# Normalised-activation transposes and hi/lo split before the up-projection, and weight prefetch with fixed SP order in the down-projection

A Trainium2 kernel in Tile, reviewed for correctness before it was run.

## The reference

~~~python
import math
import jax
import jax.numpy as jnp
from jax import lax
import numpy as np
D_MODEL = 1024
BATCH = 1
SEQ = 512
DEPTH = 1
SSM_WIDTH = 512
SSM_GROUP = 16
SSM_GROUPS = SSM_WIDTH // SSM_GROUP
SSM_STATE = 64
NSA_HEADS = 8
NSA_KV_HEADS = 2
NSA_REP = NSA_HEADS // NSA_KV_HEADS
HEAD_DIM = 64
NSA_WIDTH = NSA_HEADS * HEAD_DIM
KV_WIDTH = NSA_KV_HEADS * HEAD_DIM
CMP_BLOCK = 32
CMP_STRIDE = 16
CMP_HIDDEN = 128
SEL_BLOCK = 64
N_SELECT = 16
WINDOW = 512
Q_BLOCK = 128
N_BRANCH = 2
D_FF = 2816
CONV_WIDTH = 3
PLE_DIM = 256
EPS = 1e-6
NEG = -1e30
FORCE_BONUS = 100.0
OFF_SSM = 0
OFF_Q = OFF_SSM + SSM_WIDTH
OFF_KV = OFF_Q + NSA_WIDTH
OFF_NSA_GATE = OFF_KV + 6 * KV_WIDTH
OFF_MERGE = OFF_NSA_GATE + 3 * NSA_HEADS
IN_WIDTH = OFF_MERGE + N_BRANCH * D_MODEL
kernel_name = 'hybrid_s5_nsa_convffn_ple'
def rmsnorm(x, g):
    xf = x.astype(jnp.float32)
    y = xf * lax.rsqrt(jnp.mean(xf * xf, axis=-1, keepdims=True) + EPS)
    return (y * g.astype(jnp.float32)).astype(x.dtype)
def s5_mixer(u, a_re, a_im, log_dt, b_re, b_im, c_re, c_im, d_skip, w_glu):
    f32 = jnp.float32
    bsz, t, _ = u.shape
    uf = u.astype(f32)
    ug = uf.reshape(bsz, t, SSM_GROUPS, SSM_GROUP)
    lam = lax.complex(jnp.minimum(a_re.astype(f32), -1e-4), a_im.astype(f32))
    dt = jnp.exp(log_dt.astype(f32))[:, None]
    a_bar = jnp.exp(lam * dt)
    b_bar = lax.complex(b_re.astype(f32), b_im.astype(f32)) * ((a_bar - 1.0) / lam)[:, :, None]
    bu = lax.complex(jnp.einsum('btgc,gpc->btgp', ug, jnp.real(b_bar)),
                     jnp.einsum('btgc,gpc->btgp', ug, jnp.imag(b_bar)))
    a_seq = jnp.broadcast_to(a_bar, bu.shape)
    def combine(left, right):
        a_l, b_l = left
        a_r, b_r = right
        return a_r * a_l, a_r * b_l + b_r
    _, states = lax.associative_scan(combine, (a_seq, bu), axis=1)
    y = (jnp.einsum('gcp,btgp->btgc', c_re.astype(f32), jnp.real(states))
         - jnp.einsum('gcp,btgp->btgc', c_im.astype(f32), jnp.imag(states)))
    y = y.reshape(bsz, t, SSM_WIDTH) + d_skip.astype(f32) * uf
    y = jax.nn.gelu(y)
    y = y * jax.nn.sigmoid(y @ w_glu.astype(f32))
    return y.astype(u.dtype)
def compress_blocks(k, pe, w1, w2):
    bsz, g, t, dh = k.shape
    ch = k.reshape(bsz, g, t // CMP_STRIDE, CMP_STRIDE, dh)
    blocks = jnp.concatenate([ch[:, :, :-1], ch[:, :, 1:]], axis=3) + pe
    flat = blocks.reshape(bsz, g, blocks.shape[2], CMP_BLOCK * dh)
    return jax.nn.gelu(flat @ w1) @ w2
def nsa_mixer(q, kv, gate_logits, pe_k, pe_v, wk1, wk2, wv1, wv2):
    f32 = jnp.float32
    bsz, t, _ = q.shape
    G, R, dh = NSA_KV_HEADS, NSA_REP, HEAD_DIM
    nb = t // Q_BLOCK
    n_cmp = t // CMP_STRIDE - 1
    n_slc = t // SEL_BLOCK
    n_sel = min(N_SELECT, n_slc)
    qh = (q * (dh ** -0.5)).reshape(bsz, t, G, R, dh).transpose(0, 2, 3, 1, 4)
    kvh = kv.reshape(bsz, t, 6, G, dh).transpose(2, 0, 3, 1, 4)
    k_cmp, v_cmp, k_sel, v_sel, k_win, v_win = kvh[0], kvh[1], kvh[2], kvh[3], kvh[4], kvh[5]
    pos = jnp.arange(t)
    kc = compress_blocks(k_cmp, pe_k, wk1, wk2)
    vc = compress_blocks(v_cmp, pe_v, wv1, wv2)
    cmp_end = jnp.arange(n_cmp) * CMP_STRIDE + CMP_BLOCK - 1
    cmask = cmp_end[None, :] <= pos[:, None]
    s = jnp.einsum('bgrtd,bgnd->bgrtn', qh, kc).astype(f32)
    p_cmp = jnp.where(cmask, jax.nn.softmax(jnp.where(cmask, s, NEG), axis=-1), 0.0)
    o_cmp = jnp.einsum('bgrtn,bgnd->bgrtd', p_cmp.astype(vc.dtype), vc)
    starts = np.arange(n_cmp) * CMP_STRIDE
    sel_starts = np.arange(n_slc) * SEL_BLOCK
    overlap = jnp.asarray(((starts[:, None] < sel_starts[None, :] + SEL_BLOCK)
                           & (starts[:, None] + CMP_BLOCK > sel_starts[None, :])).astype(np.float32))
    imp = jnp.einsum('bgrtn,nj->bgtj', p_cmp, overlap)
    cur = pos // SEL_BLOCK
    blk = jnp.arange(n_slc)
    valid = blk[None, :] <= cur[:, None]
    forced = (blk[None, :] == 0) | (blk[None, :] == cur[:, None]) | (blk[None, :] == cur[:, None] - 1)
    score = jnp.where(valid, imp, -1.0) + jnp.where(forced, FORCE_BONUS, 0.0)
    _, sel_idx = lax.top_k(score, n_sel)
    n_keys = n_sel * SEL_BLOCK
    bi = jnp.arange(bsz)[:, None, None]
    gi = jnp.arange(G)[None, :, None]
    offs = jnp.arange(SEL_BLOCK)
    def sel_block(args):
        qb, ib, tb = args
        tok = (ib[..., None] * SEL_BLOCK + offs).reshape(bsz, G, Q_BLOCK * n_keys)
        kg = k_sel[bi, gi, tok].reshape(bsz, G, Q_BLOCK, n_keys, dh)
        vg = v_sel[bi, gi, tok].reshape(bsz, G, Q_BLOCK, n_keys, dh)
        m = tok.reshape(bsz, G, Q_BLOCK, n_keys) <= tb[None, None, :, None]
        sb = jnp.einsum('bgrqd,bgqkd->bgrqk', qb, kg).astype(f32)
        pb = jax.nn.softmax(jnp.where(m[:, :, None], sb, NEG), axis=-1)
        return jnp.einsum('bgrqk,bgqkd->bgrqd', pb.astype(vg.dtype), vg)
    q_blocks = qh.reshape(bsz, G, R, nb, Q_BLOCK, dh).transpose(3, 0, 1, 2, 4, 5)
    i_blocks = sel_idx.reshape(bsz, G, nb, Q_BLOCK, n_sel).transpose(2, 0, 1, 3, 4)
    t_blocks = pos.reshape(nb, Q_BLOCK)
    o_sel = lax.map(sel_block, (q_blocks, i_blocks, t_blocks))
    o_sel = o_sel.transpose(1, 2, 3, 0, 4, 5).reshape(bsz, G, R, t, dh)
    nw = WINDOW // Q_BLOCK
    def band(z):
        zb = jnp.pad(z.reshape(bsz, G, nb, Q_BLOCK, dh), ((0, 0), (0, 0), (nw, 0), (0, 0), (0, 0)))
        return jnp.concatenate([zb[:, :, j:j + nb] for j in range(nw + 1)], axis=3)
    kw = band(k_win)
    vw = band(v_win)
    kpos = ((jnp.arange(nb)[:, None] - nw) * Q_BLOCK + jnp.arange((nw + 1) * Q_BLOCK)[None, :])[:, None, :]
    qpos = t_blocks[:, :, None]
    wmask = (kpos >= 0) & (kpos <= qpos) & (qpos - kpos < WINDOW)
    qw = qh.reshape(bsz, G, R, nb, Q_BLOCK, dh)
    sw = jnp.einsum('bgrnqd,bgnkd->bgrnqk', qw, kw).astype(f32)
    pw = jax.nn.softmax(jnp.where(wmask, sw, NEG), axis=-1)
    o_win = jnp.einsum('bgrnqk,bgnkd->bgrnqd', pw.astype(vw.dtype), vw).reshape(bsz, G, R, t, dh)
    gates = jax.nn.sigmoid(gate_logits.astype(f32)).reshape(bsz, t, 3, G, R).transpose(2, 0, 3, 4, 1)[..., None]
    o = gates[0] * o_cmp + gates[1] * o_sel + gates[2] * o_win
    return o.transpose(0, 3, 1, 2, 4).reshape(bsz, t, NSA_WIDTH).astype(q.dtype)
def conv_ffn(x, w_up, conv_w, conv_b, w_down):
    hid = x @ w_up
    hid = lax.conv_general_dilated(hid, conv_w[:, None, :], window_strides=(1,),
                                   padding=[(CONV_WIDTH - 1, 0)],
                                   dimension_numbers=('NWC', 'WIO', 'NWC'),
                                   feature_group_count=hid.shape[-1]) + conv_b
    a, b = jnp.split(hid, 2, axis=-1)
    return (jax.nn.gelu(a) * b) @ w_down
def setup_inputs(seed: int = 0) -> dict:
    key = jax.random.key(seed)
    ks = jax.random.split(key, 40)
    f32 = jnp.float32
    L = DEPTH
    G, P, C = SSM_GROUPS, SSM_STATE, SSM_GROUP
    def nrm(k, shape, scale):
        return jax.random.normal(k, shape, f32) * scale
    return {
        'x': nrm(ks[0], (BATCH, SEQ, D_MODEL), 1.0),
        'p': nrm(ks[1], (DEPTH, BATCH, SEQ, PLE_DIM), 1.0),
        'g_mix': 1.0 + nrm(ks[2], (L, D_MODEL), 0.02),
        'w_in': nrm(ks[3], (L, D_MODEL, IN_WIDTH), D_MODEL ** -0.5),
        'ssm_a_re': -0.5 + nrm(ks[4], (L, G, P), 0.01),
        'ssm_a_im': math.pi * jnp.arange(P, dtype=f32) + nrm(ks[5], (L, G, P), 0.01),
        'ssm_log_dt': jax.random.uniform(ks[6], (L, G), f32, math.log(1e-3), math.log(1e-1)),
        'ssm_b_re': nrm(ks[7], (L, G, P, C), (2 * C) ** -0.5),
        'ssm_b_im': nrm(ks[8], (L, G, P, C), (2 * C) ** -0.5),
        'ssm_c_re': nrm(ks[9], (L, G, C, P), P ** -0.5),
        'ssm_c_im': nrm(ks[10], (L, G, C, P), P ** -0.5),
        'ssm_d': nrm(ks[11], (L, SSM_WIDTH), 1.0),
        'ssm_w_glu': nrm(ks[12], (L, SSM_WIDTH, SSM_WIDTH), SSM_WIDTH ** -0.5),
        'cmp_pe_k': nrm(ks[13], (L, CMP_BLOCK, HEAD_DIM), 0.02),
        'cmp_pe_v': nrm(ks[14], (L, CMP_BLOCK, HEAD_DIM), 0.02),
        'cmp_wk1': nrm(ks[15], (L, CMP_BLOCK * HEAD_DIM, CMP_HIDDEN), (CMP_BLOCK * HEAD_DIM) ** -0.5),
        'cmp_wk2': nrm(ks[16], (L, CMP_HIDDEN, HEAD_DIM), CMP_HIDDEN ** -0.5),
        'cmp_wv1': nrm(ks[17], (L, CMP_BLOCK * HEAD_DIM, CMP_HIDDEN), (CMP_BLOCK * HEAD_DIM) ** -0.5),
        'cmp_wv2': nrm(ks[18], (L, CMP_HIDDEN, HEAD_DIM), CMP_HIDDEN ** -0.5),
        'w_br_ssm': nrm(ks[19], (L, SSM_WIDTH, D_MODEL), SSM_WIDTH ** -0.5),
        'w_br_nsa': nrm(ks[20], (L, NSA_WIDTH, D_MODEL), NSA_WIDTH ** -0.5),
        'w_out': nrm(ks[21], (L, D_MODEL, D_MODEL), D_MODEL ** -0.5),
        'g_ffn': 1.0 + nrm(ks[22], (L, D_MODEL), 0.02),
        'w_up': nrm(ks[23], (L, D_MODEL, 2 * D_FF), D_MODEL ** -0.5),
        'conv_w': nrm(ks[24], (L, CONV_WIDTH, 2 * D_FF), CONV_WIDTH ** -0.5),
        'conv_b': nrm(ks[25], (L, 2 * D_FF), 0.01),
        'w_down': nrm(ks[26], (L, D_FF, D_MODEL), D_FF ** -0.5),
        'g_ple': 1.0 + nrm(ks[27], (L, D_MODEL), 0.02),
        'w_ple_gate': nrm(ks[28], (L, D_MODEL, D_MODEL), D_MODEL ** -0.5),
        'w_ple_proj': nrm(ks[29], (L, PLE_DIM, D_MODEL), PLE_DIM ** -0.5),
        'g_final': 1.0 + nrm(ks[30], (D_MODEL,), 0.02),
    }
def reference(x, p, g_mix, w_in, ssm_a_re, ssm_a_im, ssm_log_dt, ssm_b_re, ssm_b_im, ssm_c_re, ssm_c_im,
              ssm_d, ssm_w_glu, cmp_pe_k, cmp_pe_v, cmp_wk1, cmp_wk2, cmp_wv1, cmp_wv2, w_br_ssm, w_br_nsa,
              w_out, g_ffn, w_up, conv_w, conv_b, w_down, g_ple, w_ple_gate, w_ple_proj, g_final):
    h = x
    for i in range(DEPTH):
        n1 = rmsnorm(h, g_mix[i])
        z = n1 @ w_in[i]
        y_ssm = s5_mixer(z[..., OFF_SSM:OFF_Q], ssm_a_re[i], ssm_a_im[i], ssm_log_dt[i], ssm_b_re[i], ssm_b_im[i],
                         ssm_c_re[i], ssm_c_im[i], ssm_d[i], ssm_w_glu[i])
        y_nsa = nsa_mixer(z[..., OFF_Q:OFF_KV], z[..., OFF_KV:OFF_NSA_GATE], z[..., OFF_NSA_GATE:OFF_MERGE],
                          cmp_pe_k[i], cmp_pe_v[i], cmp_wk1[i], cmp_wk2[i], cmp_wv1[i], cmp_wv2[i])
        merge = jax.nn.sigmoid(z[..., OFF_MERGE:].astype(jnp.float32))
        mixed = merge[..., :D_MODEL] * (y_ssm @ w_br_ssm[i]) + merge[..., D_MODEL:] * (y_nsa @ w_br_nsa[i])
        h = h + mixed.astype(h.dtype) @ w_out[i]
        h = h + conv_ffn(rmsnorm(h, g_ffn[i]), w_up[i], conv_w[i], conv_b[i], w_down[i])
        gate = jax.nn.sigmoid(rmsnorm(h, g_ple[i]) @ w_ple_gate[i])
        h = h + gate * (p[i] @ w_ple_proj[i])
    return rmsnorm(h, g_final)
_drawn_inputs = setup_inputs
def setup_inputs(seed=0):
    import zlib
    import numpy as np
    out = dict(_drawn_inputs(seed))
    spreads = {}
    factors = {'g_mix': 8.0,
     'ssm_a_re': 200.0,
     'ssm_a_im': 77.128,
     'ssm_log_dt': 73.752,
     'ssm_b_re': 141.032,
     'ssm_b_im': 138.44,
     'ssm_c_re': 135.68,
     'ssm_c_im': 138.744,
     'cmp_pe_k': 8.0,
     'cmp_pe_v': 40.803,
     'g_ffn': 3.9,
     'conv_b': 7.834,
     'g_ple': 200.0,
     'g_final': 21.102}
    for name, (base, spread) in spreads.items():
        noise = np.random.default_rng([zlib.crc32(name.encode()), seed]).standard_normal(out[name].shape)
        drawn = base * np.exp(spread * noise) if base else spread * noise
        out[name] = jnp.asarray(drawn.astype(out[name].dtype))
    for name, factor in factors.items():
        out[name] = (out[name] * factor).astype(out[name].dtype)
    return out
~~~

## The kernel before

This version passed the check below.

Parts that the change does not touch are left out, as marked.

~~~python
import math
from contextlib import nullcontext, ExitStack
import concourse.bass as bass
import concourse.tile as tile
from concourse import mybir
from concourse._compat import with_exitstack
from concourse.masks import make_identity
F32 = mybir.dt.float32
F32R = mybir.dt.float32r
I32 = mybir.dt.int32
AF = mybir.ActivationFunctionType
ALU = mybir.AluOpType
AX = mybir.AxisListType
PSUM = bass.MemoryType.PSUM
MUL, ADD, SUB = ALU.mult, ALU.add, ALU.subtract
P = 128
T = 512
NQ = T // P
D = 1024
KD = D // P
H = 8
HD = 64
NCMP = 32
SSMW = 512
NPAIR = 16
L = 4
NCH = T // L
HC = NCH // 2
DFF = 2816
NF = DFF // P
PLE = 256
INW = 29 * P
OFF_Q = 512
OFF_KV = 1024
OFF_M = 13 * P
EPS = 1e-6
NEG = -1e30
MAGIC = 12582912.0
@with_exitstack
def hybrid_kernel(ctx: ExitStack, tc: tile.TileContext, A, out):
    nc = tc.nc
    V, G, S, PE = nc.vector, nc.gpsimd, nc.scalar, nc.tensor
# ... lines 43 to 47 left out
    def ts(o, a, s1, s2=None, op0=MUL, op1=None, e=V):
        if op1 is None:
            e.tensor_scalar(o, a, s1, None, op0=op0)
        else:
            e.tensor_scalar(o, a, s1, s2, op0=op0, op1=op1)
    def stt(o, a, s, b, op0, op1, e=V):
        e.scalar_tensor_tensor(o, a, s, b, op0=op0, op1=op1)
    gtmp = {}
    def stg(o, a, s, b, op0, op1):
        k = len(o.shape) > 2
        if k not in gtmp:
            gtmp[k] = pP.tile([P, 8, NPAIR] if k else [P, NPAIR], F32, name=f"gt{k}")
        ts(gtmp[k], a, s, None, op0, None, G)
        tt(o, gtmp[k], b, op1, G)
    def copy(o, a):
        S.activation(o, a, AF.Copy)
    def split(hi, lo, src, e=V):
        copy(hi, src)
        tt(lo, src, hi, SUB, e)
# ... lines 67 to 70 left out
    def pool(name, bufs=1, side=None, space=None):
# ... lines 72 to 76 left out
        return tc.tile_pool(**kw)
# ... lines 78 to 81 left out
    BANKS = {"acc": 2, "s": 2, "t": 2, "o": 2}
    def bank(tag, name):
        return psp.tile([P, 512], F32, tag=tag, name=name, bufs=BANKS[tag])
    def slot(p, tag, shape, dt, name):
        return p.tile(shape, dt, tag=tag, name=name, bufs=1)
    pud = ctx.enter_context(pool("bounce", space=bass.MemoryType.DRAM))
    ident = cp.tile([P, P], F32, name="ident")
    make_identity(nc, ident)
    def small(tag, n=1, bufs=4):
        return cp.tile([P, n], F32, name=tag, tag=tag, bufs=bufs)
    STEP_B = (math.sqrt(D) / 2) ** (1 / 3)
    STEP_A = (STEP_B * 3 / 8) ** (1 / 5)
    FIRST = float(0x5F3759DF - 2 ** 31 + round(math.log2(STEP_A) * 2 ** 23))
# ... lines 95 to 110 left out
    def gvec(name, p):
        g = p.tile([P, D], F32, name="g_" + name)
# ... lines 113 to 122 left out
    def norm(dst, src):
        ss = small("ss", 2)
        for i, x in enumerate(halves(src)):
            S.activation(pw.tile([P, 512], F32, name="sq", tag="mg"), x, AF.Square, accum_out=ss[:, i:i + 1])
        scaled(halves(dst), halves(src), rstd_of(ss[:, 0:1], ss[:, 1:2]))
    def to_t(xs, qt, gain, dst, banks=range(4), tags="tttt"):
        n, w = 4 // len(xs), len(xs) * P
        for b in banks:
# ... lines 131 to 146 left out
    def wraw(name, ld, row0, c0, kt, c, raw=None):
        if raw is None:
            raw = pw.tile([P, kt * c], F32, name="wr", tag="wr", bufs=3)
# ... lines 150 to 153 left out
    def wload(name, ld, row0, c0, kt, c, e=V, keep=None, raw=None):
        if raw is None:
            raw = wraw(name, ld, row0, c0, kt, c)
        if keep is None:
            hi = pw.tile([P, kt * c], F32R, name="wh", tag="wh").rearrange("p (k c) -> p k c", k=kt)
            lo = pw.tile([P, kt * c], F32R, name="wl", tag="wl").rearrange("p (k c) -> p k c", k=kt)
# ... lines 160 to 177 left out
    PR, PI = (pS.tile([P, NPAIR, 5], F32, name=n) for n in ("PR", "PI"))
    rho4 = pS.tile([P, NPAIR], F32, name="rho4")
    RC = [pS.tile([P, NPAIR], F32, name=f"RC{i}") for i in range(2)]
    COS, SIN = (pS.tile([P, 8, NPAIR], F32, name=n) for n in ("COS", "SIN"))
    bb = pS.tile([P, 2, NPAIR, 16], F32, name="bb")
    CT = pS.tile([P, 2, NPAIR, 16], F32, name="CT")
    CX = {1: [pS.tile([P, 4, 5, 2, 16], F32, name=f"CX{i}1") for i in range(2)]}
    cols = cp.tile([P, NCOLS], F32, name="cols")
# ... lines 186 to 189 left out
    bcraw = pP.tile([P, 4, NPAIR, 16], F32, name="bcraw")
# ... lines 191 to 194 left out
    rows = [wv0[:, 1].rearrange("p a b -> p (a b)"), *(px.tile([P, D], F32, name=f"row{qt}") for qt in range(1, NQ))]
    root = px.tile([P, P], F32, name="root")
    ts(root, ident, math.sqrt(D), None, MUL, None, G)
    heat = px.tile([P, P], F32, name="heat")
    V.memset(heat, 1.0)
    expo = px.tile([P, 1], F32, name="expo")
# ... lines 201 to 209 left out
    pjd = pud.tile([2, NQ, P, 512], F32, name="pjd")
# ... lines 211 to 221 left out
    VV = slot(pa, "v8", [P, NQ, 2, 2, 2, HD], F32R, "VV")
    WV = slot(pa, "kv", [P, 2, KD, 280], F32R, "WV")
    gates = pa.tile([P, NQ, 24], F32, name="gates")
    VCOLS = ((0, P, wv0[:, 0]), (P, P + 24, slot(py, "t8", [P, KD, P + 24], F32, "wv1")))
# ... lines 226 to 261 left out
    rbp, rx = {}, {}
    def rooted(qt):
        r = rx[qt] = small("rx")
        ts(r, ss4[:, qt:qt + 1], D * EPS, None, ADD, None, G)
# ... lines 266 to 286 left out
    def u_split(ct, part):
        if not part:
            uw.append([pw.tile([P, KD * P], F32R, name=n, tag=n).rearrange("p (k c) -> p k c", k=KD)
# ... lines 290 to 294 left out
    def st(name, shape=(P, NPAIR), dt=F32, tag=None):
        return pP.tile(list(shape), dt, name=name, tag=tag or name)
# ... lines 297 to 487 left out
    ud = pud.tile([4, P, L, NCH], F32, name="ud")
    Uc = slot(pS, "Uc", [P, NPAIR, NCH], F32, "Uc")
    for ct in range(4):
        un = pw.tile([P, L, NCH], F32, name="un", tag="mg")
# ... lines 492 to 497 left out
    QT = slot(cp, "h16", [P, 4, 2, T], F32R, "QT")
# ... lines 499 to 510 left out
    MS = [1.0] + [float(L << i) for i in range(7)]
# ... lines 512 to 585 left out
    FL = slot(pa, "ptc", [P, 2, 16, 2, NCMP], F32, "FL")
# ... lines 587 to 602 left out
    MID = HC // 2
# ... lines 604 to 619 left out
    with tc.issue_after(tab_at):
        maskb = pa.tile([P, T], F32, name="maskb")
# ... lines 622 to 624 left out
        maskc = pa.tile([P, NQ, NCMP], F32, name="maskc")
# ... lines 626 to 628 left out
        rowok = pa.tile([P, 1], F32, name="rowok")
# ... lines 630 to 632 left out
        blk = pa.tile([P, 4], F32, name="blk")
# ... lines 634 to 636 left out
    ZZ = [[pS.tile([P, 4, L, 2, 16], F32, name=f"Z{i}{b}") for i in range(2)] for b in range(2)]
    CX[0] = [pS.tile([P, 4, 5, 2, 16], F32, name=f"CX{i}0") for i in range(2)]
# ... lines 639 to 647 left out
    def mt4(tag, n=NCH, bufs=1):
        return pM.tile([P, 4, n], F32, name=tag, tag=tag, bufs=bufs)
    SR = [pM.tile([P, 4, NCH + 1], F32, name=f"sr{i}") for i in range(2)]
# ... lines 651 to 653 left out
    PZ = [pM.tile([P, NPAIR // 2, 2, L], F32, name=f"PZ{i}") for i in range(2)]
# ... lines 655 to 659 left out
    PZ = [t.rearrange("p a b j -> p (a b) j") for t in PZ]
    def ssm_quarter(q):
# ... lines 662 to 666 left out
        def powers(dsts, n, m, p0, p1, b0, b1, ops, e, late):
# ... lines 668 to 670 left out
            for dst, x, y, op in zip(dsts, (c0, c1), (c1, c0), ops):
                u, v = (pM.tile([P, 4, n, 16], F32, name=f"{m}{i}", tag=f"{m}{i}") for i in range(2))
# ... lines 673 to 681 left out
        WB = []
# ... lines 683 to 699 left out
        def mh(tag):
            return pM.tile([P, 2, 4, HC], F32, name=tag, tag=tag, bufs=2)
# ... lines 702 to 721 left out
        dec = pM.tile([P, 4, HC], F32, name="dec", tag="dec")
# ... lines 723 to 725 left out
        for h in range(2):
            if h:
                c4 = [pM.tile([P, 4], F32, name=f"c4{i}", tag=f"c4{i}") for i in range(4)]
# ... lines 729 to 745 left out
        un = pM.tile([P, T], F32, name="un", tag="un")
# ... lines 747 to 758 left out
    W2 = pa.tile([P, 3, HD], F32, name="W2")
    for x, n in enumerate(("cmp_wk2", "cmp_wk2", "cmp_wv2")):
        nc.sync.dma_start(W2[:, x], dr(n, 0, [[HD, P], [1, HD]]))
    KK = slot(pa, "kv", [P, 2, 2, T], F32R, "KK")
    KC = pa.tile([P, 2, 2, 64], F32R, name="KC")
# ... lines 764 to 785 left out
    def compress(i):
        hps = bank("acc", "hps")
        for c in range(2):
            if c == len(w1s[i]):
                w1s[i].append(w1load("cmp_wv1", 1, pw.tile([P, 8, P], F32, name="w1", tag="wr", bufs=3)))
# ... lines 791 to 794 left out
        hT = pw.tile([P, P], F32, name="hT", tag="mg")
# ... lines 796 to 813 left out
        VC = slot(pa, "v4", [P, 2, 4, 2, HD], F32R, "VC")
        hid = pw.tile([P, 2, 4, NCMP], F32, name="hidv", tag="mg")
        V.tensor_copy(hid, h1.rearrange("p (g n) -> p g n", g=2)[:, :, None].to_broadcast([P, 2, 4, NCMP]))
        for g in range(2):
            PE.matmul(kps[:, 64 * g:64 * g + 64], hid[:, g].rearrange("p r n -> p (r n)"), W2[:, 2],
                      start=True, stop=True)
            vc = pw.tile([P, 4, HD], F32, name="vc", tag="mg")
# ... lines 821 to 840 left out
    for q in range(4):
# ... lines 842 to 851 left out
        elif q == 2:
            VC = compress(1)
# ... lines 854 to 857 left out
    PTC = slot(pa, "ptc", [P, 2, 2, T], F32R, "PTC")
    def compressed(qt):
# ... lines 860 to 864 left out
        sc = pw.tile([P, H, NCMP], F32, name="cmps", tag="mg")
# ... lines 866 to 882 left out
    def compressed_t(qt, sc):
        pc = bank("t", "pct")
        for g in range(2):
            PE.transpose(pc[:, g * P:(g + 1) * P], sc[:, 4 * g:4 * g + 4].rearrange("p h n -> p (h n)"), ident)
        qs_ = slice(qt * P, (qt + 1) * P)
        split(PTC[:, 0, :, qs_], PTC[:, 1, :, qs_], pc[:, 0:256].rearrange("p (g t) -> p g t", g=2))
    po = sY.enter_context(pool("att_out", 1, "right"))
# ... lines 890 to 893 left out
    for k in range(3):
        y_split(k)
    ys_at = last(mybir.EngineType.Activation)
    scs = {}
    for dt_ in range(4):
# ... lines 899 to 904 left out
    for hc in range(2):
        hi, lo = wload("ssm_w_glu", SSMW, 0, hc * 256, 4, 256, V)
        if hc == 0:
            compressed_t(NQ - 1, scs[NQ - 1])
        for cc in range(2):
            c = 2 * hc + cc
            ps = bank(either(), "glu")
            for k in range(4):
                mm3(ps, hi[:, k, cc * P:(cc + 1) * P], lo[:, k, cc * P:(cc + 1) * P], ys[0][:, k], ys[1][:, k],
                    k == 0, k == 3)
            yg = pw.tile([P, T], F32, name="yg", tag="mg")
            S.activation(ps, ps, AF.Tanh, scale=0.5)
            stt(yg.rearrange("p (c j) -> p j c", j=L), ps.rearrange("p (j c) -> p j c", j=L), 1.0, yT[:, c], ADD, MUL)
            split(y2[:, 0, c], y2[:, 1, c], yg)
    oT = slot(py, "y8", [P, 4, T], F32, "oT")
# ... lines 920 to 922 left out
    class Unit:
# ... lines 924 to 927 left out
        def queries(self, prev):
            if self.br:
                self.QQ = prev.QQ
            else:
                self.QQ = pt.tile([P, 2, T], F32R, name="QQ", tag="QQ")
# ... lines 933 to 947 left out
        def softmax(self, qt, ps):
            w = P * (qt + 1)
            pp = self.pr[qt] = pt.tile([P, w], F32, name=f"pr{qt}", tag=f"pr{qt}", bufs=2 if qt == 2 else 3)
            nb, su = small("nb", 1, 8), small("su", 1, 8)
            V.tensor_tensor_reduce(out=pp, in0=ps, in1=maskb[:, T - w:], scale=-(HD ** -0.5), scalar=3e38,
                                   op0=ADD, op1=ALU.min, accum_out=nb)
            S.activation(pp, pp, AF.Exp, bias=nb, scale=-1.0, accum_out=su)
            V.reciprocal(su, su)
            c = 8 * (self.br + 1) + self.h
            ts(pp, pp, su, gates[:, qt, c:c + 1], MUL, MUL, G)
        def transposed(self, kt):
            w = T - kt * P
            ps = bank("t", "ptp")
            for qt in range(kt, NQ):
                PE.transpose(ps[:, (qt - kt) * P:(qt - kt + 1) * P],
                             self.pr[qt][:, kt * P:(kt + 1) * P], ident)
            self.ph[kt], self.pl[kt] = (pt.tile([P, T], F32R, name=n, tag=n, bufs=3)[:, :w] for n in ("ph", "pl"))
            split(self.ph[kt], self.pl[kt], ps[:, :w])
        def values(self, kt, prev):
# ... lines 967 to 976 left out
            if self.br == 1 and kt == 0:
                tmp = pw.tile([64, T], F32, name="otmp", tag="mg")
                copy(tmp, self.ops[64:128])
                tt(oT[self.r0:self.r0 + 64, self.i], self.ops[0:64], tmp, ADD)
    def ssm_branch(dt_, w):
        ps = bank("acc", "br")
        c = (dt_ % 2) * P
        for k in range(4):
            mm3(ps, w[0][:, k, c:c + P], w[1][:, k, c:c + P], y2[:, 0, k], y2[:, 1, k], k == 0, k == 3)
            yield
        stt(t1(dt_), t1(dt_), 1.0, ps, ADD, MUL)
    def ssm_branches(half):
        for d2 in (2 * half, 2 * half + 1):
            yield (lambda w, d2=d2: (ssm_branch(2 * d2 + dd, w) for dd in range(2))), \
                lambda d2=d2: wload("w_br_ssm", D, 0, d2 * 256, 4, 256, G)
    def gates_of(dst, i0, n):
        for i in range(n):
            yield (lambda w, i=i: [gate(dst(i), w)]), lambda i=i: gate_weights(i0 + i)
    def fillers():
        jobs = [*gates_of(lambda i: t1(4 + i), 4, 4), *ssm_branches(0), *ssm_branches(1),
                *gates_of(lambda i: t2()[:, i], 8, 8)]
        w = jobs[0][1]()
        for n, (steps, _) in enumerate(jobs):
# ... lines 1000 to 1008 left out
    def last_pe():
        return next(i for i in reversed(nc.cur_bb.bb.instructions) if i.engine == mybir.EngineType.PE)
    fill = fillers()
    def filled(n):
        with tc.issue_after(last_pe()):
            for _ in range(n):
                next(fill, None)
# ... lines 1016 to 1021 left out
    for n, u in enumerate(units):
# ... lines 1023 to 1025 left out
        for i in range(NQ):
# ... lines 1027 to 1033 left out
            pend = (u, kt, units[n - 1] if n else None)
            with tc.issue_after(gate_at):
                for _ in range(1 if nxt else 2):
                    next(fill, None)
    pend[0].values(pend[1], pend[2])
    attended = [last(e) for e in (mybir.EngineType.DVE, mybir.EngineType.Activation)]
    for _ in fill:
        pass
# ... lines 1042 to 1044 left out
    PARTS = [(n, e) for n in range(4) for e in range(2)]
# ... lines 1046 to 1065 left out
    oS = slot(pa, "kv", [P, 2, 4, T], F32R, "oS")
    with tc.issue_after(attended[0]), tc.issue_after(attended[1]):
        for i in range(4):
            split(oS[:, 0, i], oS[:, 1, i], oT[:, i])
# ... lines 1070 to 1079 left out
    for qt in range(NQ):
        nc.sync.dma_start(hres[:, qt], dr("x", qt * P * D, [[D, P], [1, D]]))
    D0, D1 = slice(0, 512), slice(512, 1024)
    bx, bw = ([bank(t, "wo") for _ in range(2)] for t in ("s", "acc"))
    def block(ps, n, start, js=(0, 1)):
        for j in js:
            x = slice(j * P, (j + 1) * P)
            for k in range(4):
                mm3(ps[j], lhs[n][0][:, k, x], lhs[n][1][:, k, x], wo[n][k], wo[n][4 + k], start and k == 0,
                    k == 3, not start)
    def onto_h(qp, cs, ps, js=(0, 1)):
        for j in js:
            h_ = hres[:, 2 * qp + j, cs]
            stt(h_, ps[j], 0.5, h_, MUL, ADD)
    ss2, xg2 = {}, {}
    def squares(qt, i):
        if qt not in ss2:
            ss2[qt] = cp.tile([P, 2], F32, name=f"ssn{qt}")
        S.activation(pw.tile([P, 512], F32, name="sq", tag="mg"), hres[:, qt, (D0, D1)[i]], AF.Square,
                     accum_out=ss2[qt][:, i:i + 1])
    def rooted(qt):
        if qt % 2 == 0:
            xg2[qt // 2] = slot(*((pa, "ptc"), (py, "y8"))[qt // 2], [P, 2, D], F32, f"xg{qt // 2}")
        scaled(halves(xg2[qt // 2][:, qt % 2]), halves(hres[:, qt]), rstd_of(ss2[qt][:, 0:1], ss2[qt][:, 1:2]))
    def turned(qp, tags):
        to_t([xg2[qp][:, j] for j in range(2)], 2 * qp, 0, lambda x, k, q, w: (n2h, n2l)[x][:, k, q * P:q * P + w],
             tags=tags)
    ups = {}
    def up(f, t0, t1_):
        wab, pss = ups[f]
        for ab in range(2):
            hi, lo = wab[ab]
            for k in range(KD):
                mm3(pss[ab][:, t0:t1_], hi[:, k], lo[:, k], n2h[:, k, t0:t1_], n2l[:, k, t0:t1_],
                    k == 0, k == KD - 1)
    def branch(d2, dd, w):
        dt_ = 2 * d2 + dd
        ps = bank(("o", "t")[dd], "br")
        for k in range(4):
            c = dd * P
            mm3(ps, w[0][:, k, c:c + P], w[1][:, k, c:c + P], oS[:, 0, k], oS[:, 1, k], k == 0, k == 3)
        mg = t2()[:, dt_]
        stt(mg, mg, 1.0, ps, ADD, MUL)
        stt(mg, t1(dt_), 0.5, mg, MUL, ADD)
    def branch_weights(d2):
        return wload("w_br_nsa", D, 0, d2 * 256, 4, 256, V)
    with tc.manual_schedule(engines={mybir.EngineType.PE, mybir.EngineType.Activation, mybir.EngineType.DVE}):
        wb = [branch_weights(d2) for d2 in range(2)]
# ... lines 1128 to 1144 left out
        block(bx, 1, True)
        block(bw, 7, True, (0,))
        tt(a21, a21, a22, ADD)
        operand(2, a12, *pair(2, po, "ta"))
# ... lines 1149 to 1151 left out
        operand(6, a11, *pair(6, py, "t8"))
        onto_h(0, D0, bx)
        block(bx, 6, False)
        weights(5, 0, *apart("wo5", (po, "tb"), (pa, "ptc")))
        tt(a12, a12, a11, SUB)
        onto_h(1, D1, bw, (0,))
        onto_h(0, D0, by)
        operand(5, a21, *pair(5, po, "ta"))
        operand(3, a12, *pair(3, pn, "nl"))
        for qt in range(2):
            squares(qt, 0)
        onto_h(1, D0, bx, (0,))
        tt(xs[2, 0], xs[2, 0], xs[3, 0], SUB)
        onto_h(1, D0, bx, (1,))
        tt(xs[2, 1], xs[2, 1], xs[3, 1], SUB)
        block(bx, 5, False)
        weights(4, 2, *([slot(pm_, f"m{n}{c}", [P, 2, 512], F32R, f"wo4{n}{c}") for c in range(2)] for n in (0, 3)))
        onto_h(1, D1, bx)
        operand(4, a22, *pair(4, py, "t8"))
        squares(2, 1)
        w_up0 = [wload("w_up", 2 * DFF, 0, ab * DFF, KD, P, (V, G)[ab]) for ab in range(2)]
        block(bx, 3, False)
        block(bw, 7, True, (1,))
        block(bw, 4, False, (0,))
        for qt in range(2):
            onto_h(0, D1, bx, (qt,))
            squares(qt, 1)
            rooted(qt)
        onto_h(1, D1, bw, (1,))
        squares(3, 1)
        n2h = slot(pn, "nh", [P, KD, T], F32R, "n2h")
        n2l = slot(pn, "nl", [P, KD, T], F32R, "n2l")
        turned(0, "ttoo")
        block(bw, 4, False, (1,))
        ups[0] = w_up0, [bank("s", x) for x in ("ua", "ub")]
        up(0, 0, 256)
        for qt in (2, 3):
            onto_h(1, D0, bw, (qt - 2,))
            squares(qt, 0)
            rooted(qt)
        turned(1, ("t", "t", "acc", "o"))
    sY.close()
    sA.close()
    pf = ctx.enter_context(pool("ffn", 1, "right"))
    free = {1: [f"S{i}" for i in range(18)], 2: [f"B{i}" for i in range(22)]}
    class Slot:
        def __init__(self, name, n, dt=F32, tag=None):
            self.n, self.tag, self.half = n, tag, None
            if tag is None and n == 1 and (not free[1] or shared[dt]):
                if not shared[dt]:
                    big = Slot(name, 2, dt)
                    big.users = 2
                    shared[dt].extend((big, big.parts()[:, i]) for i in range(2))
                self.half, self.t = shared[dt].pop(0)
                return
            self.tag = tag or free[n].pop(0)
            self.t = pf.tile([P, n * 512], dt, tag=self.tag, name=name, bufs=1)
        def parts(self, n=2):
            return self.t.rearrange("p (k c) -> p k c", k=n)
        def done(self):
            if self.half is None:
                free[self.n].append(self.tag)
# ... lines 1214 to 1218 left out
    NP = NF // 2
    NR = 1
    HT = T // 2
    hid = []
    class Plain:
        def __init__(self):
            self.t = [Slot(f"ffp{n}", 2, F32R) for n in range(2)]
            self.A = [[t.parts()[:, x] for x in range(2)] for t in self.t]
            self.tmp = None
        def add(self, e, x, y):
# ... lines 1229 to 1233 left out
    class Summed:
# ... lines 1235 to 1254 left out
        def split_sums(self, n):
# ... lines 1256 to 1258 left out
            t.done()
            x, y = ([x.t[:, c] for x in hl] for c in (slice(0, HT), slice(HT, T)))
            if n:
                self.A22, self.S3, self.split23 = x, y, hl
            else:
                self.S1, self.S4, self.split14 = x, y, hl
    cvs = [free[2].pop(0) for _ in range(2)]
    def convolved(f):
        pss, p_ = ups[f][1], f // 2
        if f % 2 == 0:
            hid.append(Plain() if p_ < NR else Summed())
        cv = Slot("cv", 2, tag=cvs[f % 2]).parts()
        for ab in range(2):
            ps, c, t = pss[ab], ab * NF + f, cv[:, ab]
            S.activation(t, ps, AF.Identity, bias=cvp[:, 3, c:c + 1], scale=cvp[:, 2, c:c + 1])
            stt(t[:, 1:], ps[:, :T - 1], cvp[:, 1, c:c + 1], t[:, 1:], MUL, ADD)
            stt(t[:, 2:], ps[:, :T - 2], cvp[:, 0, c:c + 1], t[:, 2:], MUL, ADD)
        S.activation(cv[:, 0], cv[:, 0], AF.Gelu_apprx_tanh)
        hid[p_].add(f % 2, cv[:, 0], cv[:, 1])
    sums = {}
    parked = []
    def park(c):
        x, y = Slot("b1", 2), Slot("b2", 2)
        with tc.issue_after(last(mybir.EngineType.SP)):
            for i, t in enumerate((x, y)):
                wraw("w_down", D, 2 * c * P, i * 512, 2, 512, raw=t.parts())
        a, b = x.parts(), y.parts()
        with tc.issue_after(last(mybir.EngineType.DVE)):
            tt(a[:, 0], b[:, 0], a[:, 0], SUB)
            tt(b[:, 0], b[:, 1], b[:, 0], SUB)
# ... lines 1289 to 1291 left out
    def store_sums():
        while parked:
            c, x, y = parked.pop()
            a, b = x.parts(), y.parts()
            sums[c] = pud.tile([4, P, 512], F32, name=f"bs{c}")
            with tc.issue_after(last(mybir.EngineType.SP)):
                for n, t in enumerate((a[:, 0], b[:, 1], b[:, 0], a[:, 1])):
                    nc.sync.dma_start(sums[c][n], t)
            x.done()
            y.done()
    def sums_split(c, n, x):
        t = Slot("ue", 2)
        nc.sync.dma_start(t.parts(), sums[c][2 * n:2 * n + 2].rearrange("n p c -> p n c"))
        split(uh[:, x], ul[:, x], t.parts())
        t.done()
    park_at = [2, 4, 6, 8, 9, 11, 13, 14, 16, 18]
    for f in range(NF):
# ... lines 1309 to 1314 left out
        for ab in range(2):
            keep = [kept[2 * ab + x].parts(KD) for x in range(2)] if kept else None
            wab.append(wload("w_up", 2 * DFF, 0, ab * DFF + f * P, KD, P, (V, G)[ab], keep=keep))
        store_sums()
        if f in park_at:
            park(NR + park_at.index(f))
        ups[f] = wab, [bank(either(), "ua"), bank("acc" if f == 1 else "s", "ub")]
        if f == 1:
            up(1, 0, 256)
            up(0, 256, 512)
            convolved(0)
            up(1, 256, 512)
            for k_ in kept:
                k_.done()
        else:
            up(f, 0, 512)
        convolved(f)
        if f >= NF - 2:
            free[2].append(cvs[f % 2])
    NSET = 4
    uh = slot(pn, "nh", [P, NSET, 2, 512], F32R, "uh")
    ul = slot(pn, "nl", [P, NSET, 2, 512], F32R, "ul")
    with tc.manual_schedule(engines={mybir.EngineType.PE}):
        def sums_b(c):
            sums_split(c, 0, (c - NR) % NSET)
        def sums_c(c):
            sums_split(c, 1, (c - NP) % NSET)
        cb = [bank(t, "dn0") for t in ("t", "t", "acc", "o")], [bank(t, "dn1") for t in ("s", "s", "acc", "o")]
        for c in range(NR):
            for i in range(2):
                hi, lo = wload("w_down", D, 2 * c * P, i * 512, 2, 512)
                sched = [(e, qt) for e in range(2) for qt in range(NQ)]
                if c == NR - 1:
                    sched = [(e, qt) for qt in range(NQ) for e in range(2)]
                for e, qt in sched:
                    qs_ = slice(qt * P, (qt + 1) * P)
                    mm3(cb[i][qt], hid[c].A[e][0][:, qs_], hid[c].A[e][1][:, qs_], hi[:, e], lo[:, e],
                        c + e == 0, c == NR - 1 and e == 1)
            hid[c].done()
        for c in range(NR, NR + 3):
            sums_b(c)
            hid[c].split_sums(0)
        for i in range(2):
            for qt in range(NQ):
                cs = (D0, D1)[i]
                tt(hres[:, qt, cs], hres[:, qt, cs], cb[i][qt], ADD)
        acc = {n: [bank(t, f"p{n}") for t in ts_] for n, ts_ in ((2, "tt"), (1, ("acc", "o")), (6, "ss"), (5, ("acc", "o")))}
        def product(n, c, lhs, rhs, js=(0, 1)):
            for j in js:
                x = slice(j * P, (j + 1) * P)
                mm3(acc[n][j], lhs[0][:, x], lhs[1][:, x], rhs[0], rhs[1], c == NR, c == NP - 1)
        def onto(qt, cs, x, op=ADD, e=V):
            tt(hres[:, qt, cs], hres[:, qt, cs], x, op, e)
        WG, n3 = [], {}
        def n3_(x, k, q, w):
            s_ = n3[q // 2, x, k // n3w[q // 2]]
            return s_.parts(n3w[q // 2])[:, k % n3w[q // 2], (q % 2) * P:(q % 2) * P + w]
        n3w = (2, 2)
        def gate_part(c):
            raw = wraw("w_ple_gate", D, 2 * c * P, 0, 2, 512)
            for k in range(2):
                wg0.append([Slot(f"wg0{x}", 1, F32R).t for x in "hl"])
                split(*wg0[-1], raw[:, k])
        def embedding(i):
            for qt in range(NQ):
                pjs[i, qt] = Slot("pj", 1).t
                nc.sync.dma_start(pjs[i, qt], pjd[i, qt])
        pjs = {}
        wg0 = []
        for n, c in enumerate(range(NR, NP)):
            h = hid[c]
            hi, lo = wload("w_down", D, 2 * c * P, 0, 2, 512)
            product(2, c, h.A[1], (hi[:, 1], lo[:, 1]))
            product(1, c, h.A[0], (hi[:, 0], lo[:, 0]))
            x = [u[:, n % NSET] for u in (uh, ul)]
            product(6, c, h.S2, (x[0][:, 1], x[1][:, 1]))
            product(5, c, h.S1, (x[0][:, 0], x[1][:, 0]))
            h.a.done()
            h.s2.done()
            if c + 3 < NP:
                sums_b(c + 3)
                hid[c + 3].split_sums(0)
            if n >= 3:
                hid[c - 3].split_sums(1)
            if n >= 7:
                sums_c(NR + n - 7)
            if n == 7:
                gate_part(0)
            elif n == 8:
                u2 = Slot("u2", 2)
                u2s = u2.parts()
        u5 = Slot("u5", 2)
        u5s = u5.parts()
        for j in range(2):
            onto(j, D0, acc[2][j])
        for j in range(2):
            copy(u2s[:, j], acc[1][j])
            onto(j, D0, acc[1][j])
        for j in range(2):
            tt(u2s[:, j], u2s[:, j], acc[6][j], ADD)
        for j in range(2):
            tt(u5s[:, j], u2s[:, j], acc[5][j], ADD)
            onto(j, D1, u5s[:, j])
        acc[3] = [bank("t", "p3") for _ in range(2)]
        acc[4] = [bank(t, "p4") for t in ("acc", "o")]
        acc[7] = [bank("s", "p7") for _ in range(2)]
        def pair_of_weights():
            return [pw.tile([P, 2, 512], F32R, name=n, tag=n) for n in ("wh", "wl")]
        def third(cs):
            w = pair_of_weights()
            raw = pw.tile([P, 2 * 512], F32, name="wr", tag="wr", bufs=3).rearrange("p (k c) -> p k c", k=2)
            for i, c in enumerate(cs):
                nc.sync.dma_start(raw[:, i], dr("w_down", (2 * c + 1) * P * 1024 + 512, [[1024, P], [1, 512]]))
            for i, c in enumerate(cs):
                split(w[0][:, i], w[1][:, i], raw[:, i])
# ... lines 1430 to 1432 left out
        def fourth(c):
            w = [u[:, (c - NP) % NSET] for u in (uh, ul)]
            for js in ((0,), (1,)) if c == NP - 1 else ((0, 1),):
                product(4, c, hid[c].A22, (w[0][:, 1], w[1][:, 1]), js)
                product(7, c, hid[c].S3, (w[0][:, 0], w[1][:, 0]), js)
                if c == NP - 1:
                    summed(js[0])
            for t in hid[c].split23:
                t.done()
        def normed(qp):
            xns = [[Slot("xn", 1) for _ in range(2)] for _ in range(2)]
            sn = pf.tile([P, 16], F32, name=f"ssn{qp}")
            for i in range(2):
                for j in range(2):
                    S.activation(pw.tile([P, 512], F32, name="sq", tag="mg"), halves(hres[:, 2 * qp + j])[i], AF.Square,
# ... lines 1448 to 1450 left out
            for j in range(2):
                scaled([t.t for t in xns[j]], halves(hres[:, 2 * qp + j]), r[:, j:j + 1])
            return xns
        def transposed(qp, xns):
            for x in range(2):
                for i in range(KD // n3w[qp]):
                    n3[qp, x, i] = Slot("n3", n3w[qp] // 2, F32R)
            for i in range(2):
                to_t([x[i].t for x in xns], 2 * qp, 1, n3_, range(2 * i, 2 * i + 2),
                     ("t", "t", "acc", "o") if qp == 0 else "tttt")
                for x in xns:
                    x[i].done()
                yield
        def summed(j):
            onto(2 + j, D0, acc[4][j], SUB)
            onto(2 + j, D0, acc[7][j])
            onto(2 + j, D1, acc[7][j])
        thirds = {0: ((0, 1), (2, 3)), 1: ((4, 5), (6, 7)), 2: ((8, 9),)}
        for n, c in enumerate((None, *range(NR, NP))):
            for ms in thirds.get(n, ()):
                third([NR + m for m in ms])
            if n == 2:
                for j in range(2):
                    onto(j, D1, acc[3][j])
                turned = transposed(0, normed(0))
                with tc.issue_after(last(mybir.EngineType.DVE)):
                    for j in range(2):
                        onto(2 + j, D0, u2s[:, j])
                        onto(2 + j, D1, u5s[:, j])
                u2.done()
                u5.done()
            if c:
                if c >= NP - 2:
                    next(turned)
                fourth(c)
                if c + 3 < NP:
                    sums_c(c + 3)
            if 1 <= n <= 3:
                hid[NP - 4 + n].split_sums(1)
            if n == 1:
                embedding(0)
# ... lines 1492 to 1494 left out
            elif n in (4, 6):
                gate_part(n // 2)
        WG.append(lambda x, k: wg0[k][x])
        after = [last(e) for e in (mybir.EngineType.DVE, mybir.EngineType.Activation)]
        turned = transposed(1, normed(1))
        wg1 = [slot(pn, t, [P, KD, 512], F32R, n) for t, n in (("nh", "wg1h"), ("nl", "wg1l"))]
        for c in range(4):
            with tc.issue_after(after[0]), tc.issue_after(after[1]):
                wload("w_ple_gate", D, 2 * c * P, 512, 2, 512, (V, G)[c % 2],
                      keep=[w[:, 2 * c:2 * c + 2] for w in wg1])
        WG.append(lambda x, k: wg1[x][:, k])
        sg4 = Slot("g4", 2)
        g4 = sg4.t
# ... lines 1508 to 1511 left out
        ss = [pf.tile([P, 8], F32, name=f"ssf{qt}") for qt in range(NQ)]
# ... lines 1513 to 1521 left out
        def gate_on(pg, c):
            sg = Slot("sgt", 1, tag=sgs[sgn[0] % 2].tag).t
            sgn[0] += 1
            S.activation(sg[:, c], pg[:, c], AF.Tanh, scale=0.5)
            return sg
        def gated_sum(hf, qt, sg, c, hc):
            stt(sg[:, c], sg[:, c], 1.0, pjs[hf, qt][:, c], ADD, MUL)
            stt(hres[:, qt, hc], sg[:, c], 0.5, hres[:, qt, hc], MUL, ADD)
        def squares(qt, x, hc):
            w = hc.stop - hc.start
            S.activation(pw.tile([P, 512], F32, name="sq", tag="mg")[:, :w], hres[:, qt, hc], AF.Square,
# ... lines 1533 to 1537 left out
        def times_g(qt, hc):
            if qt not in xns:
                xns[qt] = pw.tile([P, D], F32, name="xf", tag="wr", bufs=3)
# ... lines 1541 to 1544 left out
        def scaled_out(qt):
            r = ss[qt][:, 4:5]
            ts(xns[qt][:, 512:], xns[qt][:, 512:], r)
            stored(nc.sync, qt, 512, D)
            S.activation(xns[qt][:, :512], hres[:, qt, :512], AF.Copy, scale=r)
            stored(nc.scalar, qt, 0, 512)
        def gated(hf, qt):
            c, hc = slice(0, 512), slice(hf * 512, hf * 512 + 512)
            gated_sum(hf, qt, gate_on(gate_ps(hf, qt, c), c), c, hc)
            squares(qt, hf, hc)
            if hf == 0:
                tt(hres[:, qt, hc], hres[:, qt, hc], g4[:, hc], MUL, G)
# ... lines 1557 to 1560 left out
        def gated_last(qt):
            cs = [slice(0, 256), slice(256, 512)]
            hcs = [slice(512 + c.start, 512 + c.stop) for c in cs]
            pg = [gate_ps(1, qt, c) for c in cs]
            sg = gate_on(pg[0], cs[0])
            gated_sum(1, qt, sg, cs[0], hcs[0])
            times_g(qt, hcs[0])
            scaled_out(qt - 1)
            squares(qt, 1, hcs[0])
            onto_sum(qt, 1, 0)
            sg = gate_on(pg[1], cs[1])
            gated_sum(1, qt, sg, cs[1], hcs[1])
            V.tensor_tensor_reduce(out=sg[:, cs[1]], in0=hres[:, qt, hcs[1]], in1=hres[:, qt, hcs[1]], scale=1.0,
                                   scalar=ss[qt][:, 1:2], op0=MUL, op1=ADD, accum_out=ss[qt][:, 2:3])
            powered(qt, 2)
            r = ss[qt][:, 4:5]
            S.activation(xns[qt][:, :512], hres[:, qt, :512], AF.Copy, scale=r)
            stored(nc.scalar, qt, 0, 512)
            stt(xns[qt][:, 768:], hres[:, qt, 768:], r, g4[:, 768:], MUL, MUL)
            stored(nc.sync, qt, 768, D)
            ts(xns[qt][:, hcs[0]], xns[qt][:, hcs[0]], r)
            stored(nc.sync, qt, 512, 768)
        for n, (hf, qt) in enumerate([(hf, qt) for qp in range(2) for hf in range(2) for qt in (2 * qp, 2 * qp + 1)]):
            if n in (2, 3):
                next(turned)
            if n < 7:
                gated(hf, qt)
                if hf and qt < 2:
                    scaled_out(qt)
                continue
            with tc.manual_schedule(engines={mybir.EngineType.PE, mybir.EngineType.Activation, mybir.EngineType.DVE,
                                             mybir.EngineType.Pool}):
                gated_last(qt)
TCARGS = {"schedule_with_timeline_sim": True}
NCOLS = 284
COLS = (0, 8, 24, 28, 76, 108, NCOLS)
# ... lines 1597 to 1628 left out
_OUTS = [((1, 512, 1024), 'float32')]
def kernel(**inputs):
# ... lines 1631 to 1637 left out
    for name, a in laid_out(inputs).items():
        a = _np.ascontiguousarray(a)
        arrays[f"in_{name}_dram"] = a
        args[name] = nc.dram_tensor(f"in_{name}_dram", a.shape, _mybir.dt.from_np(a.dtype), kind="ExternalInput").ap()
    outs = []
    for i, (shape, dtype) in enumerate(_OUTS):
        dt = _mybir.dt.from_np(_np.dtype(dtype))
        outs.append(nc.dram_tensor(f"out_{i}_dram", shape, dt, kind="ExternalOutput").ap())
# ... lines 1646 to 1651 left out
~~~

## The change

The change takes the high/low split of the transposed, normalised activations apart. `turned` transposes on TensorE and writes the gained high part on ScalarE, and a new `lows` forms the low part on VectorE straight from PSUM with one fused instruction, so VectorE work can be interleaved with the residual updates and the second pair's normalisation. In the down-projection's main loop, each `w_down` tile is loaded one trip ahead of its use. SP joins the fixed-order engines there so that DMAs are issued in the written order.

~~~diff
--- before.py
+++ after.py
@@ -1101,10 +1101,23 @@
         if qt % 2 == 0:
             xg2[qt // 2] = slot(*((pa, "ptc"), (py, "y8"))[qt // 2], [P, 2, D], F32, f"xg{qt // 2}")
         scaled(halves(xg2[qt // 2][:, qt % 2]), halves(hres[:, qt]), rstd_of(ss2[qt][:, 0:1], ss2[qt][:, 1:2]))
     def turned(qp, tags):
-        to_t([xg2[qp][:, j] for j in range(2)], 2 * qp, 0, lambda x, k, q, w: (n2h, n2l)[x][:, k, q * P:q * P + w],
-             tags=tags)
+        parts = []
+        for b in range(4):
+            ps = bank(tags[b], "nt")
+            for k in range(2):
+                c = (2 * b + k) * P
+                for j in range(2):
+                    PE.transpose(ps[:, k * 256 + j * P:k * 256 + (j + 1) * P], xg2[qp][:, j, c:c + P], ident)
+            parts += [(2 * b + k, ps[:, k * 256:(k + 1) * 256]) for k in range(2)]
+        for k, x in parts:
+            S.activation(n2h[:, k, qp * 256:qp * 256 + 256], x, AF.Copy, scale=gains[:, 0, k:k + 1])
+        return parts
+    def lows(qp, parts):
+        for k, x in parts:
+            t = slice(qp * 256, qp * 256 + 256)
+            stt(n2l[:, k, t], x, gains[:, 0, k:k + 1], n2h[:, k, t], MUL, SUB)
     ups = {}
     def up(f, t0, t1_):
         wab, pss = ups[f]
         for ab in range(2):
@@ -1180,17 +1193,21 @@
         onto_h(1, D1, bw, (1,))
         squares(3, 1)
         n2h = slot(pn, "nh", [P, KD, T], F32R, "n2h")
         n2l = slot(pn, "nl", [P, KD, T], F32R, "n2l")
-        turned(0, "ttoo")
+        onto_h(1, D0, bw, (0,))
+        squares(2, 0)
+        parts = turned(0, "ttoo")
         block(bw, 4, False, (1,))
         ups[0] = w_up0, [bank("s", x) for x in ("ua", "ub")]
         up(0, 0, 256)
-        for qt in (2, 3):
-            onto_h(1, D0, bw, (qt - 2,))
-            squares(qt, 0)
-            rooted(qt)
-        turned(1, ("t", "t", "acc", "o"))
+        lows(0, parts[:4])
+        rooted(2)
+        onto_h(1, D0, bw, (1,))
+        squares(3, 0)
+        lows(0, parts[4:])
+        rooted(3)
+        lows(1, turned(1, ("t", "t", "acc", "o")))
     sY.close()
     sA.close()
     pf = ctx.enter_context(pool("ffn", 1, "right"))
     free = {1: [f"S{i}" for i in range(18)], 2: [f"B{i}" for i in range(22)]}
@@ -1333,9 +1350,9 @@
             free[2].append(cvs[f % 2])
     NSET = 4
     uh = slot(pn, "nh", [P, NSET, 2, 512], F32R, "uh")
     ul = slot(pn, "nl", [P, NSET, 2, 512], F32R, "ul")
-    with tc.manual_schedule(engines={mybir.EngineType.PE}):
+    with tc.manual_schedule(engines={mybir.EngineType.PE, mybir.EngineType.SP}):
         def sums_b(c):
             sums_split(c, 0, (c - NR) % NSET)
         def sums_c(c):
             sums_split(c, 1, (c - NP) % NSET)
@@ -1350,8 +1367,9 @@
                     qs_ = slice(qt * P, (qt + 1) * P)
                     mm3(cb[i][qt], hid[c].A[e][0][:, qs_], hid[c].A[e][1][:, qs_], hi[:, e], lo[:, e],
                         c + e == 0, c == NR - 1 and e == 1)
             hid[c].done()
+        wd = {NR: wload("w_down", D, 2 * NR * P, 0, 2, 512)}
         for c in range(NR, NR + 3):
             sums_b(c)
             hid[c].split_sums(0)
         for i in range(2):
@@ -1382,9 +1400,11 @@
         pjs = {}
         wg0 = []
         for n, c in enumerate(range(NR, NP)):
             h = hid[c]
-            hi, lo = wload("w_down", D, 2 * c * P, 0, 2, 512)
+            hi, lo = wd.pop(c)
+            if c + 1 < NP:
+                wd[c + 1] = wload("w_down", D, 2 * (c + 1) * P, 0, 2, 512)
             product(2, c, h.A[1], (hi[:, 1], lo[:, 1]))
             product(1, c, h.A[0], (hi[:, 0], lo[:, 0]))
             x = [u[:, n % NSET] for u in (uh, ul)]
             product(6, c, h.S2, (x[0][:, 1], x[1][:, 1]))
~~~

## The check

The check is the build for the chip, then a run in the instruction-level simulator with its race detector on. The run must end, and the outputs must be finite and agree with the reference within bounds. The ways it can end:

A. it passes
B. a data race: two accesses to the same memory (SBUF, PSUM or DRAM) that nothing orders, a PSUM bank conflict among them
C. a semaphore race: a wait that different increments can meet, or an increment or clear that is not ordered with a wait and can change what the wait sees
D. deadlock or hang: instructions wait on each other for ever, whether the build finds the cycle, the simulator stops, or the run times out
E. NaN or inf turns up in an output or on the way
F. wrong values: finite, but they differ from the reference by more than the check allows
G. a read of memory that was never written or still holds another tile's data, or an access out of bounds
H. the build refuses the kernel: no space, an operand or instruction that the hardware rules do not allow, or a check of the builder such as low-precision accumulation
I. the chip stops the program with an error

## The review, before the run

**Least trusted: `n2l` around `up(0, 0, 256)`.** Before the change, `turned(0, "ttoo")` called `to_t`, whose destination `(n2h, n2l)[x]` covered both halves. Both were therefore written ahead of `up(0, 0, 256)`.

Now `turned` writes only `n2h[:, k, qp * 256:qp * 256 + 256]`. The low half comes from `lows`. The new order is:

- `parts = turned(0, "ttoo")`
- `block(bw, 4, False, (1,))`
- `up(0, 0, 256)`
- `lows(0, parts[:4])`, and later `lows(0, parts[4:])`

`up` is unchanged and passes `n2l[:, k, t0:t1_]` to `mm3` for every `k` in `range(KD)`. With t0=0 and t1_=256, that is all eight k-slices of columns 0 to 255, once for each of the two `ab` halves. `lows(0, …)` writes exactly those slices: k 0–3 in the first call, k 4–7 in the second. All 16 `mm3` calls thus name `n2l` before any instruction has written it.

Dependencies follow the order of the code. A read with no earlier write gets no read-after-write edge. The later `stt(n2l…)` is instead ordered behind the read as a write-after-read. The region is also under `manual_schedule` for PE, Activation and DVE, so PE issues `up` where it is written and nothing moves `lows` ahead of it.

`n2l = slot(pn, "nl", …)` has one buffer, and that slot last held the operand of product 3 (`operand(3, a12, *pair(3, pn, "nl"))`). A tile takes its slot at its first write, which is now `lows`. At `up` the bytes are therefore still the old operand's or nobody's, or another earlier tile's. The simulator refuses such a read. If the builder objects first, the cause is the same. The body of `mm3` is not shown, but its hi/lo arguments and its use everywhere else mean it consumes the low moving operand.

**Second half of `n2l`.** `lows(1, turned(1, …))` precedes the later `up(0, 256, 512)`, so this half is ordered correctly.

**PSUM banks in `turned`/`lows`.** `turned(0)` takes two "t" and two "o" banks, and `parts` holds them until `lows(0, …)`. The bank tags are two deep. `up(0)` takes the two "s" banks and `bw` keeps "acc". Both `lows(0, …)` calls come before `turned(1, ("t", "t", "acc", "o"))`, so those banks can be released. `bw[0]` is last read by `onto_h(1, D0, bw, (0,))`, also before `turned(1)`. No slot cycle found.

**`bw` accumulation.** `onto_h(1, D0, bw, (0,))` moved up, but `block(bw, 4, False, (0,))` already precedes it. `bw[1]` is read for D0 only after `block(bw, 4, False, (1,))`. Safe.

**Residual and norm.** `squares(2, 0)` and `squares(3, 0)` each follow their D0 update. `rooted(2)` and `rooted(3)` follow both of their squares. Safe.

**Operands of `stt` in `lows`.** There is one PSUM tensor, one SBUF tensor and a [P,1] scalar. This respects the one-PSUM-input limit for VectorE on the Trainium skill's "PSUM — Partial Sum Buffer" page. The arithmetic x·gain − hi is the right low part.

**Shapes.** Each bank holds two k-slices of 256 columns, 512 fp32 in all, which is exactly one bank. Each transpose is 128×128. Safe.

**`w_down` prefetch.** `wd[NR]` is loaded before the loop, each trip pops c and loads c+1, and the guard `c + 1 < NP` stops at the end. Two wh/wl pairs are live at once. `w_up0` already keeps two pairs, so the buffers suffice. Trip c+1 reuses the slot of c−1, whose products come earlier on PE.

**SP in fixed order.** The DMAs wait only on earlier code, such as slots freed by earlier readers, and the `sums` DRAM tiles stored in the f loop. Data edges point forward and no SP DMA waits on a later SP DMA, so no hang was found.

Chances: A 3%, B 4%, C 1%, D 6%, E 4%, F 5%, G 69%, H 7%, I 1%.

Forecast: G

## The result

The version read memory that it had not written, or went out of bounds.

~~~text
RuntimeError: Attempt to read data for sbuf tensor n2l_4547 (id: 738) accessed memory that's potentially conflicting with
  - so3_4398 (line 86, id: 708)
~~~

## The repair

A later version passed the same check. Against the failing version:

~~~diff
--- before.py
+++ after.py
@@ -1193,24 +1193,24 @@
         onto_h(1, D1, bw, (1,))
         squares(3, 1)
         n2h = slot(pn, "nh", [P, KD, T], F32R, "n2h")
         n2l = slot(pn, "nl", [P, KD, T], F32R, "n2l")
         onto_h(1, D0, bw, (0,))
         squares(2, 0)
         parts = turned(0, "ttoo")
         block(bw, 4, False, (1,))
         ups[0] = w_up0, [bank("s", x) for x in ("ua", "ub")]
-        up(0, 0, 256)
         lows(0, parts[:4])
         rooted(2)
         onto_h(1, D0, bw, (1,))
         squares(3, 0)
         lows(0, parts[4:])
+        up(0, 0, 256)
         rooted(3)
         lows(1, turned(1, ("t", "t", "acc", "o")))
     sY.close()
     sA.close()
     pf = ctx.enter_context(pool("ffn", 1, "right"))
     free = {1: [f"S{i}" for i in range(18)], 2: [f"B{i}" for i in range(22)]}
     class Slot:
         def __init__(self, name, n, dt=F32, tag=None):
             self.n, self.tag, self.half = n, tag, None
~~~

## Which parts matter

Each of these was run through the same check:

- only the part of the repair at lines 1202 to 1202 (from `up(0, 0, 256)`) of the failing version: read memory that it had not written, or went out of bounds ("RuntimeError: Attempt to read data for psum tensor ua_4591 (id: 232) accessed memory that's potentially conflicting with /   - wo_4115 (line 84, id: 214)")
- only the part of the repair at lines 1208 to 1208 (from `rooted(3)`) of the failing version: read memory that it had not written, or went out of bounds, as before

## Why

**The fault.** The change split the old `to_t` call of `turned` in two. `turned` now writes only the high half, `n2h[:, k, qp * 256:qp * 256 + 256]`. The low half is written by `lows`, with `stt(n2l[:, k, t], x, gains[:, 0, k:k + 1], n2h[:, k, t], MUL, SUB)`.

The first consumer stayed where it was. The failing order is `parts = turned(0, "ttoo")`, `block(bw, 4, False, (1,))`, `up(0, 0, 256)`, then `lows(0, parts[:4])` and, further down, `lows(0, parts[4:])`.

`up(0, 0, 256)` makes 2 × KD = 16 `mm3` calls. Each names `n2l[:, k, t0:t1_]` for columns 0 to 255, with k from 0 to 7. `lows` with qp = 0 writes exactly these slices: k 0–3 in its first call and k 4–7 in its second. So none of the 16 operands had been written when `up` was issued.

**Why nothing delayed the read.** Dependencies are taken from the order in which the code issues instructions. A read with no earlier write gets no edge from a writer. The later `lows` is instead held behind the read. PE, Activation and DVE are also under `tc.manual_schedule` here, so their written order stands.

**How the message arises.** `n2l` is `slot(pn, "nl", …)`, a one-buffer slot. Its last user before this was product 3's operand, placed by `operand(3, a12, *pair(3, pn, "nl"))`. Line 86, which the tool names, is the `p.tile` call inside `slot`. Bytes that the call reads at `n2l`'s address still belonged to `so3_4398`, so the simulator refused the read of `n2l_4547`. The bodies of `pair` and `operand` are left out, but the slot tag and the digit 3 in the name agree.

**The repair.** It removes `up(0, 0, 256)` from before `lows` and puts it after `lows(0, parts[4:])`. Every slice of `n2l` that the call reads then has a writer earlier in the code, so the dependency is real and the check is not merely silenced. The full repair passed.

The runs of parts show that both lines are needed:

- **Only the removal.** Columns 0 to 255 of `ua` are never computed, because the later `up(0, 256, 512)` fills only the other half. `convolved(0)` reads the whole bank. The tool reports a read of `ua_4591` over bytes of `wo_4115`, an earlier tile from `bank` (line 84).
- **Only the insertion.** The early call remains and the run fails as before.

**What has nothing to do with it.** The repair leaves alone the moved `onto_h` and `squares` calls, the new PSUM handling in `turned`, the `w_down` prefetch through `wd`, and SP in the down-projection's `manual_schedule`. All of them are in the version that passed.

**Not settled.** Moving `up` to just after `lows(0, parts[4:])` but in another place relative to `rooted(3)` was not run. Nor was moving both `lows(0, …)` calls above the original `up`. The effect of the repair on run time is not shown.

## On a chip

Very likely it would do harm, though it was not run on a chip: nothing orders the write of `n2l` before the matmuls, so TensorE would multiply by whatever earlier tiles left in the slot, product 3's operand among them, and add a wrong low term to columns 0 to 255 of the first up-projection tile (f = 0), with no error raised. This rests on the code order, the reused one-buffer slot and the earlier tile named in the tool message.

## The review in hindsight

The review was right in letter and cause. The deciding step was to take the new writer and the unchanged reader together: "`turned` writes only `n2h[:, k, qp * 256:qp * 256 + 256]`", while `up` "passes `n2l[:, k, t0:t1_]` to `mm3` for every `k`". It then counted the slices and found that `lows(0, …)` covers exactly what `up(0, 0, 256)` had already read.

It also named the earlier tenant of the slot, product 3's operand through `pair(3, pn, "nl")`, which agrees with `so3` in the message. It hedged with "the old operand's or nobody's"; the run settled that the bytes at which it stopped were the old operand's. Its clearances of the banks, the prefetch and the SP order are consistent with the repaired version, which keeps those parts and passed.

## What to carry to other kernels

When one helper that wrote several outputs is split so that some are written later, list every reader of each output and check that it still comes after the write in code order. Automatic dependency tracking does not help if the read comes first in the code: the later write is then merely ordered behind the read. In a slot with a single buffer, such a read can find a previous tile's data. When moving a call that fills half of a PSUM bank, move it rather than drop it: the run without the call failed on the unwritten half.
